# A two-layer transformer trunk with mixed attention and grouped expert routing

A Trainium2 kernel in raw Bass, and a series of changes to it. Each change is traced through the code, then its result is given.

The kernel keeps 256 tokens in `x_sb` and runs two layers, each an attention mixer of eight jobs followed by a mixture of 16 experts. The sync engine streams weights into the six units of `ring`, the tensor engine does all matmuls and transposes into eight PSUM banks, the scalar engine does exponentials, logarithms, squares and copies, the vector engine does the remaining arithmetic, and the Pool engine builds constants once. `route` writes `n_turns` (16 or 64), and each engine but Pool loads it and runs one expert turn per count, with `take` and `give` selecting up to 64 tokens and `take`, `give`, `hid` and their like overlaid on `qkT`. Ordering comes from semaphores, most of them made once per layer, and an engine orders its own dependent instructions with `own` or by waiting on a semaphore that it raised itself.

## The inputs

The reference program's inputs, by name, type and shape:

~~~text
x: float32 [1, 256, 1024]
norm_mix_g: float32 [2, 1024]
norm_ffn_g: float32 [2, 1024]
ab_w_in: float32 [1, 1024, 3072]
a_q_gain: float32 [1, 64]
a_k_gain: float32 [1, 64]
a_lam_q1: float32 [1, 64]
a_lam_k1: float32 [1, 64]
a_lam_q2: float32 [1, 64]
a_lam_k2: float32 [1, 64]
a_subln_g: float32 [1, 128]
ab_w_out: float32 [1, 1024, 1024]
c_w_in: float32 [1, 1024, 3088]
c_b_f: float32 [1, 16]
c_q_gain: float32 [1, 64]
c_k_gain: float32 [1, 64]
c_w_out: float32 [1, 1024, 1024]
moe_w_group: float32 [2, 1024, 4]
moe_b_group: float32 [2, 4]
moe_w_router: float32 [2, 1024, 16]
moe_b_router: float32 [2, 16]
moe_w_gate: float32 [2, 16, 1024, 1024]
moe_w_up: float32 [2, 16, 1024, 1024]
moe_w_down: float32 [2, 16, 1024, 1024]
~~~

## The kernel

This version passes the check below. Parts that the changes do not touch are left out, as marked.

~~~python
import math
from contextlib import ExitStack
from types import SimpleNamespace
import concourse.bass as bass
from concourse import mybir
F32 = mybir.dt.float32
BF16 = mybir.dt.bfloat16
I32 = mybir.dt.int32
ALU = mybir.AluOpType
ACT = mybir.ActivationFunctionType
AX_X = mybir.AxisListType.X
P = 128
D = 1024
T = 256
NT = T // P
NC = D // P
HALF = D // 2
SUB = NC // 2
COLS = 512
UNITS = 6
UNIT = SUB * D
HD = 64
A_HEADS, B_HEADS, C_HEADS = 4, 8, 16
JOBS = 8
N_GROUPS, PER_GROUP = 4, 4
N_EXPERTS = N_GROUPS * PER_GROUP
NR = N_GROUPS + N_EXPERTS
SLOTS = 64
ROUNDS = T // SLOTS
EPS = 1e-6
NEG = -1e30
SW = 3 * P
LAYERS = 2
LAM_INIT = 0.8 - 0.6 * math.exp(-0.3 * 0)
STEPS = 2 * UNITS
SCALE = HD ** -0.5
EVEN_UNITS = [("norm", 0), ("norm", 4), ("v", 0), ("scaled", 8), ("plain", 12), ("v", HALF)]
ODD_UNITS = [("norm", 0), ("norm", 4), ("norm", 8), ("norm", 12), ("v", 0), ("v", HALF)]
PLAN = [EVEN_UNITS, ODD_UNITS]
EVEN_SIGNALS = [
    "b_ln",
    "o_squared", "o_sumsq",
    "sub_spread", "sub_applied",
]
ODD_SIGNALS = [
    "pt_dve",
    "forget_psum", "forget_abs", "forget_ln", "cum_ready",
]
SIGNALS = [
    "squares_summed",
    "rsq_in",
    "rsq_guess",
    "hn_ready",
    "ht_psum",
    "ht_ready",
    "proj_psum",
    "proj_out",
    "squared",
    "sumsq_psum",
    "root_done",
    "root_spread",
    "root_applied",
    "scores_psum",
    "max_ready",
    "exp_done",
    "p_ready",
    "t_psum",
    "pt_act",
    "o_psum",
    "o_ready",
    "out_psum",
    "x_mixed",
    "logits_psum", "logits_T", "logits2_psum", "logits_ready",
    "rt_shift", "rt_exp", "rt_gap", "rt_gap_exp", "chosen", "rank_psum", "slots_ready",
    "acc_seeded",
    "take_ready",
    "gathered",
    "xt_ready",
    "gate_exp", "gate_plus", "gate_inv", "gate_act", "hid_ready",
    "give_ready",
    "giveT_psum", "giveT_ready", "hidT_psum", "hidT_ready", "y_ready", "scattered",
    "moe_out",
]
def trunk(nc, x, norm_mix_g, norm_ffn_g, ab_w_in, a_q_gain, a_k_gain, a_lam_q1, a_lam_k1, a_lam_q2,
          a_lam_k2, a_subln_g, ab_w_out, c_w_in, c_b_f, c_q_gain, c_k_gain, c_w_out, moe_w_group,
          moe_b_group, moe_w_router, moe_b_router, moe_w_gate, moe_w_up, moe_w_down, out):
    with ExitStack() as ctx:
        def sb(name, shape, dt=F32):
            return ctx.enter_context(nc.sbuf_tensor(name, shape, dt))
        def sem(name):
            return ctx.enter_context(nc.semaphore(name))
        ring = sb("ring", [P, UNITS, UNIT])
        w_out_sb = sb("w_out_sb", [P, NC, D])
        x_sb = sb("x_sb", [P, NT, D])
        hn = sb("hn", [P, NT, D])
        oT = hn[:, :, :].rearrange("p a (b t) -> p (a b) t", t=T)
        hT = sb("hT", [P, NC, T])
        o_squares = hT[:, 0:A_HEADS, :]
# ... lines 99 to 136 left out
        root_y = sb("root_y", [P, T])
        root_t = root_ln
        nmax = sb("nmax", [P, 2, 4])
        rsum = sb("rsum", [P, 2, 4])
        rinv = sb("rinv", [P, 2, 4])
        forget = [probs_flat[0:96, T * i:T * (i + 1)] for i in range(5)]
        cum = [sb(f"cum{i}", [96, T], BF16) for i in range(3)]
        cum_pos = sb("cum_pos", [96, T], BF16)
        cum_neg = sb("cum_neg", [96, T], BF16)
        logT = probs_flat[0:NR, 0:T]
        v_flat = v_sb[:, :, :].rearrange("p a b -> p (a b)")
        lg = v_flat[:, 0:NT * NR].rearrange("p (t n) -> p t n", t=NT)
        rt = v_flat[:, 64:64 + 14 * NT * 4].rearrange("p (k t n) -> p k t n", k=14, t=NT)
        picked = v_flat[:, 192:224].rearrange("p (t g e) -> p t g e", t=NT, g=N_GROUPS)
        chosen_f = v_flat[:, 224:256].rearrange("p (t e) -> p t e", t=NT)
        weight_of = v_flat[:, 256:256 + NT * (ROUNDS * N_EXPERTS + 1)].rearrange("p (t e) -> p t e", t=NT)
        chosen_bf = sb("chosen_bf", [P, NT, N_EXPERTS], BF16)
        most = sb("most", [P, 2])
        slot_of = sb("slot_of", [P, NT, ROUNDS * N_EXPERTS + 1])
        n_turns = sb("n_turns", [P, LAYERS], I32)
        qk_flat = qkT[:, :, :].rearrange("p a b -> p (a b)")
        xT = qk_flat[:, 0:512].rearrange("p (c s) -> p c s", c=NC)
        take = qk_flat[:, 512:768].rearrange("p (t s) -> p t s", t=NT)
        give = qk_flat[:, 768:1024].rearrange("p (t s) -> p t s", t=NT)
        giveT = qk_flat[:, 1024:1280]
        gate_e = qk_flat[:, 1536:2048]
        sig = qk_flat[:, 2048:2560]
        hid = qk_flat[:, 2560:3072]
        hidT = qk_flat[:, 3072:3584].rearrange("p (s t) -> p s t", s=SUB)
        y_sb = qk_flat[:, 3584:4096]
        bank = [ctx.enter_context(nc.psum_tensor(f"bank{i}", [P, COLS], F32)) for i in range(8)]
        ACC, GATE, UP, Y, MISC = bank[0:4], bank[4], bank[5], bank[6], bank[7]
        O_BANK, SUM_BANK = bank[6], bank[7]
        pool_step = sem("pool_step")
        consts_made = sem("consts_made")
        act_step = sem("act_step")
        dve_step = sem("dve_step")
        x_loaded = sem("x_loaded")
        params_loaded = sem("params_loaded")
        router_loaded = sem("router_loaded")
        forget_loaded = sem("forget_loaded")
        forget_zeroed = sem("forget_zeroed")
        tables_made = sem("tables_made")
        lam_sums = sem("lam_sums")
        lam_exp = sem("lam_exp")
        out_stored = sem("out_stored")
        wout_loaded = sem("wout_loaded")
        layers = []
        for i in range(LAYERS):
            s = SimpleNamespace(**{name: sem(f"{name}_{i}")
                                   for name in SIGNALS + (ODD_SIGNALS if i else EVEN_SIGNALS)})
            s.unit_loaded = [sem(f"unit_loaded_{i}_{u}") for u in range(UNITS)]
            s.unit_used = [sem(f"unit_used_{i}_{u}") for u in range(UNITS)]
            layers.append(s)
        CONSTS = 16
        PARAMS = 16 * 25
        ROUTER, FORGET, WIN = 16 * 8, 16 * 9, 16 * 2
        w_in = [ab_w_in[0], c_w_in[0]]
        w_out = [ab_w_out[0], c_w_out[0]]
        norm_steps = [sum(2 for k, _ in units if k == "norm") for units in PLAN]
        SUBLN = 4
        def is_b(layer, job):
            return layer == 0 and job >= A_HEADS
        def rows(w):
            return w.rearrange("(h p s) n -> h p s n", h=2, s=SUB)
        def win_view(u):
            return ring[:, u, :].rearrange("p (c n) -> p c n", c=NC)
        def expert_rhs(u, s, half):
            return ring[:, u, s * D + HALF * half:s * D + HALF * (half + 1)]
        def maps_before(layer, job):
            return job + max(0, job - A_HEADS) if layer == 0 else 2 * job
        def roots_before(layer, which):
            names = ("mix", "qk", "sub", "ffn") if layer == 0 else ("mix", "qk", "ffn")
            return names.index(which) + 1
        def spread(column, shape):
            return column.to_broadcast(shape)
        def by_chunk(t, h, s):
            return hn[:, t, HALF * h:HALF * (h + 1)].rearrange("p (q s) -> p s q", s=SUB)[:, s, :]
        def gains(table, layer, h, n):
            g = table[:, layer, SUB * h:SUB * (h + 1)]
            return g.rearrange("p (c a) -> p c a", a=1).to_broadcast([P, SUB, n])
        def map_cols(i):
            return slice(0, P) if i == 0 else slice(P, SW)
        block = ctx.enter_context(nc.Block())
        @block.sync
        def _(sp):
            for t in range(NT):
                sp.dma_start(x_sb[:, t, :], x[0, t * P:(t + 1) * P, :]).then_inc(x_loaded, 16)
            def load_win(layer, u):
                for h in range(2):
                    sp.dma_start(win_view(u)[:, SUB * h:SUB * (h + 1), :],
                                 rows(w_in[layer])[h, :, :, COLS * u:COLS * (u + 1)]
                                 ).then_inc(layers[layer].unit_loaded[u], 16)
            def load_wout(layer):
                sp.dma_start(w_out_sb[:, :, :], w_out[layer].rearrange("(c p) n -> p c n", p=P)
                             ).then_inc(wout_loaded, 16)
            def load_unit(layer, u, e):
                w = (moe_w_gate, moe_w_up, moe_w_down)[u // 2][layer]
                src = w[bass.ds(e, 1)].rearrange("e (h p s) n -> (e h) p (s n)", h=2, s=SUB)[u % 2]
                sp.dma_start(ring[:, u, :], src).then_inc(layers[layer].unit_loaded[u], 16)
            for u in range(UNITS):
                load_win(0, u)
            load_wout(0)
            for layer in range(LAYERS):
                s = layers[layer]
                for u in range(UNITS):
                    sp.wait_ge(s.proj_psum, 2 * u + 2)
                    load_unit(layer, u, 0)
                if layer + 1 < LAYERS:
                    sp.wait_ge(s.out_psum, 4)
                    load_wout(layer + 1)
                sp.wait_ge(s.slots_ready, 1)
                turns = sp.value_load(n_turns[0:1, layer:layer + 1], min_val=N_EXPERTS,
                                      max_val=ROUNDS * N_EXPERTS)
                with sp.Fori(1, turns) as v:
                    for u in range(UNITS):
                        sp.wait_ge(s.unit_used[u], v)
                        sp.nop(nofuse=True)
                        load_unit(layer, u, v & (N_EXPERTS - 1))
                if layer + 1 < LAYERS:
                    for u in range(UNITS):
                        sp.wait_ge(s.unit_used[u], turns)
                        load_win(layer + 1, u)
            for q in range(4):
                sp.wait_ge(layers[-1].moe_out, q + 1)
                t, h = q // 2, q % 2
                sp.dma_start(out[0, t * P:(t + 1) * P, HALF * h:HALF * (h + 1)],
                             x_sb[:, t, HALF * h:HALF * (h + 1)]).then_inc(out_stored, 16)
            sp.wait_ge(out_stored, 64)
        @block.gpsimd
        def _(pool):
            steps = [0]
            def own(ins):
                steps[0] += 1
                ins.then_inc(pool_step, 1)
                pool.wait_ge(pool_step, steps[0])
            made_before = [0]
            def made(ins):
                made_before[0] += 1
                ins.then_inc(consts_made, 1)
                pool.wait_ge(consts_made, made_before[0])
            def select(out_ap, in_ap, pattern, cmp, base, mult, fill):
                return pool.affine_select(out=out_ap, in_=in_ap, pattern=pattern, compare_op=cmp,
                                          fill=fill, base=base, channel_multiplier=mult)
            own(pool.memset(ident[:, :], 0.0))
            made(select(ident[:, :], ident[:, :], [[-1, P]], ALU.not_equal, 0, 1, 1.0
                   ))
            own(pool.memset(ident_bf[:, :], 0.0))
            made(select(ident_bf[:, :], ident_bf[:, :], [[-1, P]], ALU.not_equal, 0, 1, 1.0
                   ))
            own(pool.memset(slide[:, :], 0.0))
            made(pool.memset(slide[0:HD, 30:31], 1.0))
            made(pool.memset(slide[HD:P, 31:32], 1.0))
            own(pool.memset(slide_all[:, :], 0.0))
            made(pool.memset(slide_all[:, 31:32], 1.0))
            made(pool.iota(dist[:, 0:P], [[-1, P]], base=0, channel_multiplier=1,
                      allow_small_or_imprecise_dtypes=True))
            made(pool.iota(dist[:, P:SW], [[-1, T]], base=P, channel_multiplier=1,
                      allow_small_or_imprecise_dtypes=True))
            own(pool.memset(mask_causal[:, :], 0.0))
            made(select(mask_causal[:, 0:P], mask_causal[:, 0:P], [[-1, P]], ALU.is_ge, 0, 1, NEG
                   ))
            made(select(mask_causal[:, 2 * P:SW], mask_causal[:, 2 * P:SW], [[-1, P]], ALU.is_ge, 0, 1,
                   NEG))
            own(pool.memset(mask_strict[:, :], 0.0))
            made(select(mask_strict[:, 0:P], mask_strict[:, 0:P], [[1, P]], ALU.is_gt, 0, -1, NEG
                   ))
            made(select(mask_strict[:, 2 * P:SW], mask_strict[:, 2 * P:SW], [[1, P]], ALU.is_gt, 0, -1,
                   NEG))
            own(pool.memset(neg_ones[:, :], -1.0))
            made(select(neg_from[:, :], neg_ones[:, :], [[-1, P]], ALU.is_ge, 0, 1, 0.0
                   ))
            own(pool.memset(ones_bf[:, :], 1.0))
            made(select(before_bf[:, :], ones_bf[:, :], [[1, P]], ALU.is_gt, 0, -1, 0.0
                   ))
            made(select(strict[:, :], ones_bf[:, :], [[1, P]], ALU.is_gt, 0, -1, 0.0
                   ))
            made(pool.iota(slot_id[:, :, :], [[0, 2], [1, SLOTS]], base=0, channel_multiplier=0,
                      allow_small_or_imprecise_dtypes=True))
            own(pool.memset(sel_head[:, :], 0.0))
            for g in range(3):
                part = sel_head[32 * g:32 * (g + 1), :]
                last = select(part, part, [[-1, C_HEADS]], ALU.not_equal, 0, 1, 1.0)
                own(last)
            made(pool.iota(desc4[:, :], [[-1, 4]], base=4, channel_multiplier=0,
                      allow_small_or_imprecise_dtypes=True))
        @block.scalar
        def _(act):
            def load(dst, src):
                act.dma_start(dst, src).then_inc(params_loaded, 16)
            for i in range(LAYERS):
                for g, dst in ((norm_mix_g, gain_mix), (norm_ffn_g, gain_ffn)):
                    for h in range(2):
                        load(dst[:, i, SUB * h:SUB * (h + 1)],
                             g[i].rearrange("(h p s) -> h p s", h=2, s=SUB)[h])
            for i, (q, k) in enumerate(((a_q_gain, a_k_gain), (c_q_gain, c_k_gain))):
                for j, g in enumerate((q, k)):
                    for m in range(2):
                        load(g_qk[HD * m:HD * (m + 1), i, j:j + 1], g[0].rearrange("(p a) -> p a", a=1))
            load(g_sub[:, :], a_subln_g[0].rearrange("(p a) -> p a", a=1))
            for j, g in enumerate((a_lam_q1, a_lam_k1, a_lam_q2, a_lam_k2)):
# ... lines 338 to 355 left out
            def own(ins):
                steps[0] += 1
                ins.then_inc(act_step, 1)
                act.wait_ge(act_step, steps[0])
            def sum_squares(s, t):
                act.activation(hn[:, t, :], x_sb[:, t, :], ACT.Square,
                               accum_out=ssq[:, t:t + 1]).then_inc(s.squares_summed, 1)
            def root_guess(s, n, r, c):
                act.wait_ge(s.rsq_in, n)
                own(act.activation(root_ln[0:r, 0:c], root_x[0:r, 0:c], ACT.Ln))
                act.activation(root_y[0:r, 0:c], root_ln[0:r, 0:c], ACT.Exp, scale=-0.5
                               ).then_inc(s.rsq_guess, 1)
            def slots_free(layer, j):
                s = layers[layer]
                if j >= 2 and is_b(layer, j - 2):
                    act.wait_ge(s.o_psum, j - 1)
                elif j >= 2:
                    act.wait_ge(s.t_psum, maps_before(layer, j - 1))
            def exponentials(layer, j):
                s = layers[layer]
                for m in range(2):
                    slot = 2 * (j % 2) + m
                    if is_b(layer, j):
                        act.wait_ge(s.scores_psum, 2 * j + m + 1)
                        if j >= 2 and is_b(layer, j - 2):
                            act.wait_ge(s.t_psum, maps_before(layer, j - 1))
                        elif j >= 2:
                            act.wait_ge(s.o_psum, j - 1)
                        z = pT[:, slot, :]
                        own(act.activation(z, bank[2 + slot][:, 0:SW], ACT.Abs))
                        own(act.activation(z, z, ACT.Exp, scale=-1.0))
                        act.activation(z, z, ACT.Ln, bias=1.0).then_inc(s.b_ln, 1)
                        continue
                    act.wait_ge(s.max_ready, 2 * j + m + 1)
                    if m == 0:
                        slots_free(layer, j)
                    b = bank[2 + slot]
                    for i in range(NT):
                        k = 2 * m + i
                        last = act.activation(probs[:, slot, map_cols(i)], b[:, map_cols(i)], ACT.Exp,
                                              bias=nmax[:, j % 2, k:k + 1],
                                              accum_out=rsum[:, j % 2, k:k + 1])
                    last.then_inc(s.exp_done, 1)
            def second(layer, j):
                s = layers[layer]
                if is_b(layer, j):
                    slots_free(layer, j)
                    for m in range(2):
                        slot = 2 * (j % 2) + m
                        act.wait_ge(s.t_psum, maps_before(layer, j) + m + 1)
                        act.activation(probs[:, slot, :], bank[2 + slot][:, 0:SW], ACT.Exp
                                       ).then_inc(s.exp_done, 1)
                    return
                act.wait_ge(s.t_psum, maps_before(layer, j) + 1)
                if j >= 2:
                    act.wait_ge(s.o_psum, j - 1)
                act.activation(pT[:, 2 * (j % 2), :], bank[0][:, 0:SW], ACT.Copy).then_inc(s.pt_act, 1)
            def output(layer, j):
                s = layers[layer]
                act.wait_ge(s.o_psum, j + 1)
                act.activation(oT[:, j, :], O_BANK[:, 0:T], ACT.Copy).then_inc(s.o_ready, 1)
                if layer == 0 and j < A_HEADS:
                    act.wait_ge(s.o_ready, j + 1)
                    act.activation(o_squares[:, j, :], oT[:, j, :], ACT.Square
                                   ).then_inc(s.o_squared, 1)
            for layer in range(LAYERS):
                s = layers[layer]
                for t in range(NT):
                    if layer == 0:
                        act.wait_ge(x_loaded, 16 * NT)
                    else:
                        act.wait_ge(layers[layer - 1].moe_out, 4)
                    sum_squares(s, t)
                root_guess(s, roots_before(layer, "mix"), P, NT)
                if layer == 0:
                    act.wait_ge(lam_sums, 1)
                    act.activation(lam_s[:, 2:4], lam_s[:, 0:2], ACT.Exp).then_inc(lam_exp, 1)
                done = 0
                for j in range(STEPS):
                    kind, first = PLAN[layer][j // 2]
                    if kind == "norm":
                        act.wait_ge(s.proj_out, j + 1)
                        if done >= 2:
                            act.wait_ge(s.sumsq_psum, done - 1)
                        c = first + 2 * (j % 2)
                        act.activation(squares[done % 2],
                                       qkT[:, c:c + 2, :].rearrange("p a b -> p (a b)"), ACT.Square
                                       ).then_inc(s.squared, 1)
                        done += 1
                root_guess(s, roots_before(layer, "qk"), 32, T)
                if layer == 1:
                    act.wait_ge(s.forget_abs, 1)
                    own(act.activation(forget[2], forget[1], ACT.Exp, scale=-1.0))
                    act.activation(forget[3], forget[2], ACT.Ln, bias=1.0).then_inc(s.forget_ln, 1)
                for i in range(JOBS + 2):
                    if layer == 0 and i == SUBLN + 3:
# ... lines 452 to 456 left out
                    if i >= 2:
                        output(layer, i - 2)
                act.wait_ge(s.x_mixed, 4)
                for t in range(NT):
                    sum_squares(s, t)
                root_guess(s, roots_before(layer, "ffn"), P, NT)
                act.wait_ge(s.rt_shift, 1)
                act.activation(rt[:, 2], rt[:, 1], ACT.Exp).then_inc(s.rt_exp, 1)
                act.wait_ge(s.rt_gap, 1)
                act.activation(rt[:, 12, :, 1:2], rt[:, 12, :, 0:1], ACT.Exp).then_inc(s.rt_gap_exp, 1)
                act.wait_ge(s.slots_ready, 1)
                turns = act.value_load(n_turns[0:1, layer:layer + 1], min_val=N_EXPERTS,
                                       max_val=ROUNDS * N_EXPERTS)
                with act.Fori(0, turns) as v:
                    act.wait_ge(s.unit_used[1], v + 1)
                    act.activation(gate_e, GATE[:, :], ACT.Exp, scale=-1.0).then_inc(s.gate_exp, 1)
                    act.wait_ge(s.giveT_psum, v + 1)
                    act.activation(giveT, GATE[:, 0:T], ACT.Copy).then_inc(s.giveT_ready, 1)
                    act.wait_ge(s.unit_used[5], v + 1)
                    act.activation(y_sb, Y[:, :], ACT.Copy).then_inc(s.y_ready, 1)
        @block.vector
        def _(dve):
            steps = [0]
            def own(ins):
                steps[0] += 1
                ins.then_inc(dve_step, 1)
                dve.wait_ge(dve_step, steps[0])
            ts, tt, stt = nc.vector.tensor_scalar, nc.vector.tensor_tensor, nc.vector.scalar_tensor_tensor
            def root(s, n, src, r, c, count):
                xs, ys, tmp = root_x[0:r, 0:c], root_y[0:r, 0:c], root_t[0:r, 0:c]
                ts(xs, src, 1.0 / count, EPS, ALU.mult, ALU.add).then_inc(s.rsq_in, 1)
                dve.wait_ge(s.rsq_guess, n)
                own(stt(tmp, xs, -0.5, ys, ALU.mult, ALU.mult))
                own(tt(tmp, tmp, ys, ALU.mult))
                return stt(ys, tmp, 1.5, ys, ALU.add, ALU.mult)
# ... lines 492 to 567 left out
            def third(layer, j):
                s = layers[layer]
                if layer == 0:
                    return
                dve.wait_ge(s.t_psum, maps_before(layer, j) + 2)
                if j >= 2:
                    dve.wait_ge(s.o_psum, j - 1)
                nc.vector.tensor_copy(pT[:, 2 * (j % 2) + 1, :], bank[1][:, 0:SW]).then_inc(s.pt_dve, 1)
            def forget_gate(s):
# ... lines 577 to 590 left out
                for g in range(3):
                    r = slice(32 * g, 32 * (g + 1))
                    nc.vector.tensor_copy(cum_pos[r, :], cum[g][r, :])
                    last = ts(cum_neg[r, :], cum[g][r, :], -1.0, None, ALU.mult)
                last.then_inc(s.cum_ready, 1)
            def first_of(row_max, values, out_ap):
                own(tt(rt[:, 3], values, spread(row_max, [P, NT, 4]), ALU.is_equal))
                d = desc4[:, :].rearrange("p (a k) -> p a k", a=1).to_broadcast([P, NT, 4])
                own(tt(rt[:, 4], rt[:, 3], d, ALU.mult))
                own(nc.vector.tensor_reduce(rt[:, 5, :, 0:1], rt[:, 4], AX_X, ALU.max))
                own(tt(out_ap, d, spread(rt[:, 5, :, 0:1], [P, NT, 4]), ALU.is_equal))
            def route(layer):
                s = layers[layer]
                reduce = nc.vector.tensor_reduce
                dve.wait_ge(s.logits_psum, 1)
                ts(logT, Y[0:NR, 0:T], b_rt[:, layer:layer + 1], None, ALU.add
                   ).then_inc(s.logits_T, 1)
                dve.wait_ge(s.logits2_psum, 1)
                own(nc.vector.tensor_copy(lg[:, :, :], MISC[:, 0:NT * NR].rearrange(
                    "p (t n) -> p t n", t=NT)))
# ... lines 611 to 613 left out
                tt(rt[:, 1], groups, spread(rt[:, 0, :, 0:1], [P, NT, 4]), ALU.subtract
                   ).then_inc(s.rt_shift, 1)
                first_of(rt[:, 0, :, 0:1], groups, rt[:, 6])
                in_group = rt[:, 6].rearrange("p t (g a) -> p t g a", a=1).to_broadcast(
# ... lines 618 to 627 left out
                tt(rt[:, 12, :, 0:1], rt[:, 8, :, 1:2], rt[:, 8, :, 0:1], ALU.subtract
                   ).then_inc(s.rt_gap, 1)
                dve.wait_ge(s.rt_exp, 1)
                own(reduce(rt[:, 13, :, 0:1], rt[:, 2], AX_X, ALU.add))
                dve.wait_ge(s.rt_gap_exp, 1)
                own(stt(rt[:, 13, :, 1:2], rt[:, 12, :, 1:2], 1.0, rt[:, 13, :, 0:1], ALU.add, ALU.mult))
                own(nc.vector.reciprocal(rt[:, 13, :, 2:3], rt[:, 13, :, 1:2]))
                own(tt(rt[:, 13, :, 3:4], rt[:, 13, :, 2:3], rt[:, 12, :, 1:2], ALU.mult))
                own(tt(rt[:, 3], rt[:, 9], spread(rt[:, 13, :, 2:3], [P, NT, 4]), ALU.mult))
                own(tt(rt[:, 4], rt[:, 11], spread(rt[:, 13, :, 3:4], [P, NT, 4]), ALU.mult))
                own(tt(rt[:, 3], rt[:, 3], rt[:, 4], ALU.add))
                own(tt(rt[:, 4], rt[:, 9], rt[:, 11], ALU.add))
                for t in range(NT):
                    def over_groups(value):
                        return value[:, t:t + 1, :].to_broadcast([P, N_GROUPS, PER_GROUP])
                    tt(chosen_f[:, t].rearrange("p (g e) -> p g e", g=N_GROUPS), in_group[:, t],
                       over_groups(rt[:, 4]), ALU.mult)
                    last = tt(weight_of[:, t, 0:N_EXPERTS].rearrange("p (g e) -> p g e", g=N_GROUPS),
                              in_group[:, t], over_groups(rt[:, 3]), ALU.mult)
                own(last)
                nc.vector.tensor_copy(chosen_bf[:, :, :], chosen_f[:, :, :]).then_inc(s.chosen, 1)
                for r in range(1, ROUNDS):
                    nc.vector.tensor_copy(weight_of[:, :, N_EXPERTS * r:N_EXPERTS * (r + 1)],
                                          weight_of[:, :, 0:N_EXPERTS])
                nc.vector.tensor_copy(weight_of[:, :, ROUNDS * N_EXPERTS:], weight_of[:, :, 0:1])
                dve.wait_ge(s.rank_psum, 1)
                own(stt(picked[:, :, :, :].rearrange("p t g e -> p t (g e)"),
                        Y[:, 0:NT * N_EXPERTS].rearrange("p (t e) -> p t e", t=NT), 1.0,
                        chosen_f[:, :, :], ALU.add, ALU.mult))
                for r in range(ROUNDS):
                    last = ts(slot_of[:, :, N_EXPERTS * r:N_EXPERTS * (r + 1)],
                              picked[:, :, :, :].rearrange("p t g e -> p t (g e)"),
                              -1.0 - SLOTS * r, None, ALU.add)
                own(last)
                own(reduce(most[:, 0:1], Y[:, NT * N_EXPERTS:(NT + 1) * N_EXPERTS], AX_X, ALU.max))
                own(ts(most[:, 1:2], most[:, 0:1], float(SLOTS), float((ROUNDS - 1) * N_EXPERTS),
                       ALU.is_gt, ALU.mult))
                ts(n_turns[:, layer:layer + 1], most[:, 1:2], float(N_EXPERTS), None, ALU.add
                   ).then_inc(s.slots_ready, 1)
            own(nc.vector.memset(wf3[:, :, :], 0.0))
            nc.vector.memset(b_f[:, :], 0.0).then_inc(forget_zeroed, 1)
            nc.vector.memset(slot_of[:, :, ROUNDS * N_EXPERTS:], -1.0).then_inc(forget_zeroed, 1)
            for layer in range(LAYERS):
                s = layers[layer]
# ... lines 672 to 676 left out
                for j in range(STEPS):
                    kind, at = PLAN[layer][j // 2]
                    dve.wait_ge(s.proj_psum, j + 1)
                    if kind == "v":
                        dst = v_sb[:, j % 2, at:at + COLS]
# ... lines 682 to 684 left out
                    if kind == "scaled":
                        ts(dst, bank[j % 2][:, :], SCALE, None, ALU.mult).then_inc(s.proj_out, 1)
                    else:
                        nc.vector.tensor_copy(dst, bank[j % 2][:, :]).then_inc(s.proj_out, 1)
                    if j == norm_steps[layer]:
                        dve.wait_ge(s.sumsq_psum, norm_steps[layer])
                        root(s, roots_before(layer, "qk"), SUM_BANK[0:32, 0:T], 32, T, HD
                             ).then_inc(s.root_done, 1)
                    first_spread = STEPS - 2
                    if j >= first_spread:
                        for g in range(applied, min(spreads, applied + 4)):
                            dve.wait_ge(s.root_spread, g + 1)
                            is_k = 1 if 2 * g >= spreads else 0
                            q2 = qkT[:, 2 * g:2 * g + 2, :].rearrange("p a b -> p (a b)")
                            stt(q2, q2, g_qk[:, layer, is_k:is_k + 1], bank[2 + g % 4][:, :],
                                ALU.mult, ALU.mult).then_inc(s.root_applied, 1)
                            applied = g + 1
                if layer == 1:
                    forget_gate(s)
                for i in range(JOBS + 2):
                    if layer == 0 and i == SUBLN + 3:
                        dve.wait_ge(s.o_sumsq, SUBLN)
                        root(s, roots_before(layer, "sub"), SUM_BANK[0:32, 0:T], 32, T, P
                             ).then_inc(s.root_done, 1)
                    b_now = i < JOBS and is_b(layer, i)
                    if i < JOBS and not b_now:
# ... lines 711 to 716 left out
                if layer == 0:
                    for g in range(2):
                        dve.wait_ge(s.sub_spread, g + 1)
                        o2 = oT[:, 2 * g:2 * g + 2, :].rearrange("p a b -> p (a b)")
                        stt(o2, o2, g_sub[:, :], bank[g][:, :], ALU.mult, ALU.mult
                            ).then_inc(s.sub_applied, 1)
                for q in range(4):
                    dve.wait_ge(s.out_psum, q + 1)
                    xq = x_sb[:, q // 2, HALF * (q % 2):HALF * (q % 2 + 1)]
                    tt(xq, bank[2 + q][:, :], xq, ALU.add).then_inc(s.x_mixed, 1)
                if layer == 0:
                    dve.wait_ge(router_loaded, ROUTER)
                normalise(layer, "ffn", gain_ffn)
                route(layer)
                def make_take(n):
                    for t in range(NT):
                        last = ts(take[:, t, :], slot_id[:, :, :].rearrange("p a b -> p (a b)"),
                                  slot_of[:, t, bass.ds(n, 1)], None, ALU.is_equal)
                    last.then_inc(s.take_ready, 1)
                def make_give(n):
                    for t in range(NT):
                        last = ts(give[:, t, :], slot_id[:, :, :].rearrange("p a b -> p (a b)"),
                                  slot_of[:, t, bass.ds(n, 1)], weight_of[:, t, bass.ds(n, 1)],
                                  ALU.is_equal, ALU.mult)
                    last.then_inc(s.give_ready, 1)
                def leave_gathered():
                    for h, b in enumerate((MISC, Y)):
                        last = tt(xT[:, SUB * h:SUB * (h + 1), :],
                           b[:, :].rearrange("p (c t) -> p c t", c=SUB)[:, :, 0:SLOTS],
                           gains(gain_ffn, layer, h, SLOTS), ALU.mult)
                    last.then_inc(s.xt_ready, 1)
                dve.wait_ge(s.slots_ready, 1)
                turns = dve.value_load(n_turns[0:1, layer:layer + 1], min_val=N_EXPERTS,
                                       max_val=ROUNDS * N_EXPERTS)
                make_take(0)
                make_give(0)
                dve.wait_ge(s.gathered, 1)
                leave_gathered()
                with dve.Fori(0, turns) as v:
                    make_take(v + 1)
                    dve.wait_ge(s.gate_exp, v + 1)
                    ts(sig, gate_e, 1.0, None, ALU.add).then_inc(s.gate_plus, 1)
                    dve.wait_ge(s.gate_plus, v + 1)
                    nc.vector.reciprocal(sig, sig).then_inc(s.gate_inv, 1)
                    dve.wait_ge(s.gate_inv, v + 1)
                    tt(sig, GATE[:, :], sig, ALU.mult).then_inc(s.gate_act, 1)
                    dve.wait_ge(s.gate_act, v + 1)
                    dve.wait_ge(s.unit_used[3], v + 1)
                    tt(hid, UP[:, :], sig, ALU.mult).then_inc(s.hid_ready, 1)
                    dve.wait_ge(s.gathered, v + 2)
                    leave_gathered()
                    dve.wait_ge(s.giveT_psum, v + 1)
                    make_give(v + 1)
                    dve.wait_ge(s.hidT_psum, v + 1)
                    nc.vector.tensor_copy(hidT, MISC[:, :].rearrange("p (s t) -> p s t", s=SUB)
                                          ).then_inc(s.hidT_ready, 1)
                dve.wait_ge(s.scattered, turns)
                for q in range(4):
                    nc.vector.tensor_copy(x_sb[:, q // 2, HALF * (q % 2):HALF * (q % 2 + 1)],
                                          ACC[q][:, :]).then_inc(s.moe_out, 1)
        @block.tensor
        def _(pe):
            mm = nc.tensor.matmul
            def tokens_across(s, n):
                for g in range(4):
                    t, h = g // 2, g % 2
                    pe.wait_ge(s.hn_ready, NT * n + t + 1)
                    for c in range(SUB):
                        last = nc.tensor.transpose(bank[2 + g][:, P * c:P * (c + 1)],
                                                   by_chunk(t, h, c), ident[:, :])
                    last.then_inc(s.ht_psum, 1)
            def scores(layer, j):
                s = layers[layer]
# ... lines 790 to 794 left out
                if j >= 2:
                    pe.wait_ge(s.exp_done, 2 * (j - 1))
                if is_b(layer, j):
                    for m in range(2):
# ... lines 799 to 801 left out
                    for m in range(2):
                        r = slice(HD * m, HD * (m + 1))
                        mm(banks[m][:, T:SW], qkT[r, ck, P:T], qkT[r, cq, P:T], start=False,
                           stop=False, skip_group_check=True).then_inc(s.scores_psum, 1)
                    return
                for m in range(2):
# ... lines 808 to 821 left out
                for i in range(NT):
                    for m in range(2):
# ... lines 824 to 827 left out
                        if i == NT - 1:
                            last.then_inc(s.scores_psum, 1)
            def across(layer, j):
                s = layers[layer]
# ... lines 832 to 873 left out
            def sub_sum(s, j):
                pe.wait_ge(s.o_squared, j + 1)
                mm(SUM_BANK[0:32, 0:T], slide_all[:, 31 - j:63 - j], o_squares[:, j, :],
                   start=(j == 0), stop=(j == SUBLN - 1)).then_inc(s.o_sumsq, 1)
# ... lines 878 to 883 left out
                def spread_roots(g0, g1):
                    for g in range(g0, g1):
                        if g >= 4:
                            pe.wait_ge(s.root_applied, g - 3)
                        for c in range(2):
                            for m in range(2):
                                k = 2 * (2 * g + c) + m
                                last = mm(bank[2 + g % 4][HD * m:HD * (m + 1), T * c:T * (c + 1)],
                                          ident[0:32, k:k + 1].to_broadcast([32, HD]),
                                          root_y[0:32, :], start=True, stop=True)
                        last.then_inc(s.root_spread, 1)
# ... lines 895 to 994 left out
                def gather():
                    for c in range(NC):
                        b = MISC if c < SUB else Y
                        k = c % SUB
                        for t in range(NT):
                            last = mm(b[:, P * k:P * (k + 1)], by_chunk(t, c // SUB, k),
                                      take[:, t, :], start=(t == 0), stop=(t == NT - 1))
                    last.then_inc(s.gathered, 1)
                def two_halves(b, left, units):
                    for h, u in enumerate(units):
                        pe.wait_ge(s.unit_loaded[u], v * 16 + (WIN + 16))
                        for k in range(SUB):
                            for half in range(2):
                                last = mm(b[SLOTS * half:SLOTS * (half + 1), :], left(h, k),
                                          expert_rhs(u, k, half), start=(h == 0 and k == 0),
                                          stop=(h == 1 and k == SUB - 1))
                        last.then_inc(s.unit_used[u], 1)
                    return last
# ... lines 1013 to 1044 left out
INPUTS = ["x", "norm_mix_g", "norm_ffn_g", "ab_w_in", "a_q_gain", "a_k_gain", "a_lam_q1", "a_lam_k1",
# ... lines 1046 to 1048 left out
def kernel(**inputs):
# ... lines 1050 to 1054 left out
    for name in INPUTS:
        a = np.ascontiguousarray(inputs[name])
        arrays[f"in_{name}"] = a
        args.append(nc.dram_tensor(f"in_{name}", a.shape, mybir.dt.from_np(a.dtype),
                                   kind="ExternalInput").ap())
    args.append(nc.dram_tensor("out_0", (1, T, D), F32, kind="ExternalOutput").ap())
# ... lines 1061 to 1064 left out
~~~

## The check

Each version is built for the chip and then run in the instruction-level simulator with its race detector on. The run must end, and the outputs must be finite and agree with the reference within bounds. A version can fail by a data race (a PSUM bank conflict among them), a semaphore race, a deadlock, NaN or inf, wrong values, a read of memory that it has not written, or a refusal by the build. The simulator fills memory that was never written with NaN and refuses most reads of bytes that still belong to an earlier tile.

## Change 1, to the kernel above

~~~diff
--- before.py
+++ after.py
@@ -749,11 +749,16 @@
                 turns = dve.value_load(n_turns[0:1, layer:layer + 1], min_val=N_EXPERTS,
                                        max_val=ROUNDS * N_EXPERTS)
                 make_take(0)
-                make_give(0)
                 dve.wait_ge(s.gathered, 1)
                 leave_gathered()
                 with dve.Fori(0, turns) as v:
                     make_take(v + 1)
+                    dve.wait_ge(s.giveT_psum, v)
+                    for t in range(NT):
+                        last = ts(give[:, t, :], slot_id[:, :, :].rearrange("p a b -> p (a b)"),
+                                  slot_of[:, t, bass.ds(v, 1)], weight_of[:, t, bass.ds(v, 1)],
+                                  ALU.is_equal, ALU.mult)
+                    last.then_inc(s.give_ready, 1)
                     dve.wait_ge(s.gate_exp, v + 1)
                     ts(sig, gate_e, 1.0, None, ALU.add).then_inc(s.gate_plus, 1)
                     dve.wait_ge(s.gate_plus, v + 1)
~~~

This change removes the `make_give(0)` ahead of the loop and builds `give` for turn `v` near the top of each turn after a wait on `giveT_psum`, keeping `make_give(v + 1)` later in the turn. Two things are to be checked: whether each `give_ready` count the tensor engine waits for stands for one finished `give`, and whether no write to `give` can overlap a transpose that reads it.

`make_give` ends in `last.then_inc(s.give_ready, 1)`, and the new block does too. In the kernel above, one raise before the loop and one per turn make count k stand for `give` of turn k - 1. Now turn 0 raises counts 1 and 2 for columns 0 and 1, and turn 1 raises 3 for column 1 again and 4 for column 2. Counts 2 and 3 stand for the same `give`.

`make_give(v + 1)` runs late in turn v, and turn v + 1 rewrites `give[:, 0, :]` at its top. Between them lie a wait on `hidT_psum`, which concerns `hid`, written before the late `give`, and a wait for `giveT_psum` at v + 1, already met before it. No vector-engine line waits on `give_ready`. The Trainium skill's page "VectorE: DVE Perf Modes" says the gap after a Vector op is no data-visibility fence, so the two writes into `qkT` are unordered. Both write column v + 1's values, so this pair alone would leave a chip the same bytes; the check still counts it as a race.

Verdict: it fails with a data race.

Result: the version failed with a data race.

~~~text
RaceCondition: Single-core race (core 0)
WRITE(qkT) without proper synchronization with prior op WRITE(qkT) which is DVE instruction #183, but this WRITE is only synchronized with DVE instructions through #182.
Prior Instruction I-1078 : DVE TensorScalarPtr out=[dt.float32@qkT_set+768:[[4096, 128], [1, 128]]] in=[dt.float32@slot_id_set:[[128, 128], [1, 128]], dt.float32@slot_of_set:R[DVE_tmp_1029][[130, 128], [1, 1]], dt.float32@v_sb_set:R[DVE_tmp_1083][[2048, 128], [1, 1]]] op0=AluOpType.is_equal reverse0=False op1=AluOpType.mult reverse1=False apply_transpose=False is_tensor_scalar_addr=False is_scalar_tensor_tensor=False is_tensor_tensor_scan=False negate_second_output=False 
[cut]
~~~

## Change 2, to the kernel above

~~~diff
--- before.py
+++ after.py
@@ -745,7 +745,6 @@
                            b[:, :].rearrange("p (c t) -> p c t", c=SUB)[:, :, 0:SLOTS],
                            gains(gain_ffn, layer, h, SLOTS), ALU.mult)
                     last.then_inc(s.xt_ready, 1)
-                dve.wait_ge(s.slots_ready, 1)
                 turns = dve.value_load(n_turns[0:1, layer:layer + 1], min_val=N_EXPERTS,
                                        max_val=ROUNDS * N_EXPERTS)
                 make_take(0)
~~~

This change removes the vector engine's own wait on `slots_ready` between `route(layer)` and the `value_load` of `n_turns`. Two things are to be checked: whether the write of `n_turns` that raises `slots_ready` has landed before the vector engine's `value_load` reads it, and whether the `slot_of` columns read by `make_take(0)` and `make_give(0)` are complete by then.

The last instruction of `route` is the `ts` into `n_turns[:, layer:layer + 1]` with `.then_inc(s.slots_ready, 1)`. It is not wrapped in `own`, so up to the `value_load` `slots_ready` alone tells of its completion. The definitions of `make_take`, `make_give` and `leave_gathered` emit nothing where they stand, so the next vector-engine instruction is `dve.value_load(n_turns[0:1, layer:layer + 1], ...)`, which reads that cell. The last wait before it, from `own` on `most[:, 1:2]`, covers the vector engine's work only up to the instruction ahead of the `n_turns` write. The waits on `slots_ready` in the scalar and sync blocks hold those engines only. The Trainium skill's page "VectorE: DVE Perf Modes" reports a `[P,1]` result read stale by the next op when no semaphore stands between them. The read of `n_turns` races with its write.

`slot_of` is filled by four `ts` closed by `own(last)`, and two more `own` waits follow. Column 0 of `weight_of` is closed by an earlier `own(last)`. Both are complete. The raced value is `turns`, so the vector engine's trip count need not match the other engines'.

Verdict: it fails with a data race.

Result: the version failed with a data race.

~~~text
RaceCondition: Single-core race (core 0)
READ(n_turns) without proper synchronization with prior op WRITE(n_turns) which is DVE instruction #168, but this READ is only synchronized with DVE instructions through #167.
Prior Instruction I-1003 : DVE TensorScalarPtr wait:S[dve_step]>=68 out=[dt.int32@n_turns_set:[[2, 128], [1, 1]]] in=[dt.float32@most_set+1:[[2, 128], [1, 1]], 16] op0=AluOpType.add reverse0=False op1=AluOpType.bypass reverse1=False apply_transpose=False is_tensor_scalar_addr=False is_scalar_tensor_tensor=False is_tensor_tensor_scan=False negate_second_output=False  update:S[slots_ready_0]++1
Current Instruction I-1005 : DVE TensorLoad out=[R[DVE_tmp_load_n_turns_1004]] in=[dt.int32@n_turns_set:[[2, 1], [1, 1]]] 
~~~

## Change 3, to the kernel above

~~~diff
--- before.py
+++ after.py
@@ -649,7 +649,6 @@
                 for r in range(1, ROUNDS):
                     nc.vector.tensor_copy(weight_of[:, :, N_EXPERTS * r:N_EXPERTS * (r + 1)],
                                           weight_of[:, :, 0:N_EXPERTS])
-                nc.vector.tensor_copy(weight_of[:, :, ROUNDS * N_EXPERTS:], weight_of[:, :, 0:1])
                 dve.wait_ge(s.rank_psum, 1)
                 own(stt(picked[:, :, :, :].rearrange("p t g e -> p t (g e)"),
                         Y[:, 0:NT * N_EXPERTS].rearrange("p (t e) -> p t e", t=NT), 1.0,
@@ -733,12 +732,6 @@
                         last = ts(take[:, t, :], slot_id[:, :, :].rearrange("p a b -> p (a b)"),
                                   slot_of[:, t, bass.ds(n, 1)], None, ALU.is_equal)
                     last.then_inc(s.take_ready, 1)
-                def make_give(n):
-                    for t in range(NT):
-                        last = ts(give[:, t, :], slot_id[:, :, :].rearrange("p a b -> p (a b)"),
-                                  slot_of[:, t, bass.ds(n, 1)], weight_of[:, t, bass.ds(n, 1)],
-                                  ALU.is_equal, ALU.mult)
-                    last.then_inc(s.give_ready, 1)
                 def leave_gathered():
                     for h, b in enumerate((MISC, Y)):
                         last = tt(xT[:, SUB * h:SUB * (h + 1), :],
@@ -749,11 +742,16 @@
                 turns = dve.value_load(n_turns[0:1, layer:layer + 1], min_val=N_EXPERTS,
                                        max_val=ROUNDS * N_EXPERTS)
                 make_take(0)
-                make_give(0)
                 dve.wait_ge(s.gathered, 1)
                 leave_gathered()
                 with dve.Fori(0, turns) as v:
                     make_take(v + 1)
+                    dve.wait_ge(s.giveT_psum, v)
+                    for t in range(NT):
+                        last = ts(give[:, t, :], slot_id[:, :, :].rearrange("p a b -> p (a b)"),
+                                  slot_of[:, t, bass.ds(v, 1)], weight_of[:, t, bass.ds(v, 1)],
+                                  ALU.is_equal, ALU.mult)
+                    last.then_inc(s.give_ready, 1)
                     dve.wait_ge(s.gate_exp, v + 1)
                     ts(sig, gate_e, 1.0, None, ALU.add).then_inc(s.gate_plus, 1)
                     dve.wait_ge(s.gate_plus, v + 1)
@@ -765,8 +763,6 @@
                     tt(hid, UP[:, :], sig, ALU.mult).then_inc(s.hid_ready, 1)
                     dve.wait_ge(s.gathered, v + 2)
                     leave_gathered()
-                    dve.wait_ge(s.giveT_psum, v + 1)
-                    make_give(v + 1)
                     dve.wait_ge(s.hidT_psum, v + 1)
                     nc.vector.tensor_copy(hidT, MISC[:, :].rearrange("p (s t) -> p s t", s=SUB)
                                           ).then_inc(s.hidT_ready, 1)
~~~

This change drops `make_give` and the last-column copy of `weight_of`, and builds `give` once per turn at the top of the loop behind a wait on `giveT_psum`. Two things are to be checked: whether the `give_ready` and `giveT_psum` waits let every turn proceed without `give` being overwritten while read, and whether every `weight_of` column indexed by `v` has been written.

The new block raises `give_ready` once per turn, so turn v raises count v + 1 for its own `give`, the number that `make_give(0)` and `make_give(v + 1)` gave before. Turn 0 waits for `giveT_psum` at 0, which holds at once, and count 1 precedes the wait on `gate_exp`. Turn v waits for count v, the transposes of turn v - 1, whose `give` was announced at the top of that turn. The scalar engine reads the gate product from `GATE` before it copies `giveT` from the same bank, so a turn's transposed `give` is wanted only after its gate. No circle forms. `giveT_psum` at v also means that the old `give` was both written and read before the new write starts.

`dve.Fori(0, turns)` with `turns` 16 or 64 keeps v at 63 or below. Columns 0 to 15 of `weight_of` come from the `tt`, and the copies for r = 1 to 3 fill 16 to 63. All are issued before the instruction that raises `slots_ready`, which the vector engine awaits. The dropped copy filled only column 64, which nothing reads now.

Verdict: it passes the check.

Result: the version passed the check.

## Change 4, on top of change 3

~~~diff
--- before.py
+++ after.py
@@ -149,10 +149,10 @@
         rt = v_flat[:, 64:64 + 14 * NT * 4].rearrange("p (k t n) -> p k t n", k=14, t=NT)
         picked = v_flat[:, 192:224].rearrange("p (t g e) -> p t g e", t=NT, g=N_GROUPS)
         chosen_f = v_flat[:, 224:256].rearrange("p (t e) -> p t e", t=NT)
-        weight_of = v_flat[:, 256:256 + NT * (ROUNDS * N_EXPERTS + 1)].rearrange("p (t e) -> p t e", t=NT)
+        weight_of = v_flat[:, 256:384].rearrange("p (t e) -> p t e", t=NT)
         chosen_bf = sb("chosen_bf", [P, NT, N_EXPERTS], BF16)
         most = sb("most", [P, 2])
-        slot_of = sb("slot_of", [P, NT, ROUNDS * N_EXPERTS + 1])
+        slot_of = sb("slot_of", [P, NT, ROUNDS * N_EXPERTS + 2])
         n_turns = sb("n_turns", [P, LAYERS], I32)
         qk_flat = qkT[:, :, :].rearrange("p a b -> p (a b)")
         xT = qk_flat[:, 0:512].rearrange("p (c s) -> p c s", c=NC)
@@ -415,8 +415,10 @@
                 act.wait_ge(s.o_psum, j + 1)
                 act.activation(oT[:, j, :], O_BANK[:, 0:T], ACT.Copy).then_inc(s.o_ready, 1)
                 if layer == 0 and j < A_HEADS:
+                    if j >= 2:
+                        act.wait_ge(s.o_sumsq, j - 1)
                     act.wait_ge(s.o_ready, j + 1)
-                    act.activation(o_squares[:, j, :], oT[:, j, :], ACT.Square
+                    act.activation(pT[:, 2 * (j % 2) + 1, 0:T], oT[:, j, :], ACT.Square
                                    ).then_inc(s.o_squared, 1)
             for layer in range(LAYERS):
                 s = layers[layer]
~~~

This change narrows `weight_of` by one column per token tile, widens `slot_of` by one, and has `output` write its squares into `pT` slots behind a wait on `o_sumsq`. Two things are to be checked: whether the matmul in `sub_sum` reads the buffer that the Square activation writes, and whether each `pT` slot is free of other readers and writers when the squares go in.

The Square activation now writes `pT[:, 2 * (j % 2) + 1, 0:T]`, while `sub_sum` still feeds `o_squares[:, j, :]`, a view of `hT`, to its matmul. `o_squared` is still raised, so the matmul sums what earlier use left in `hT`. That fault lies in values.

Jobs 0 to 3 put their squares into slots 1, 3, 1 and 3. In layer 0 `is_b` holds from job 4, and `exponentials` builds job 4's `z = pT[:, slot, :]` in slots 0 and 1 once `o_psum` reaches 3, then hands each over with `b_ln`. Job 6, the next user of these slots, waits for `t_psum` at `maps_before(layer, 5)`, which is 6. Until then slot 1 belongs to job 4. `output(layer, 2)` is released by the same `o_psum` of 3, with `o_sumsq` at 1 and `o_ready` at 3, and none of these follows the use of job 4's `z`. Job 2's squares therefore go into slot 1 unordered with the work that `b_ln` releases there. This race in `pT` is met during the jobs, before any output exists.

Verdict: it fails with a data race.

Result: the version failed with a data race.

~~~text
RaceCondition: Single-core race (core 0)
WRITE(pT) without proper synchronization with prior op WRITE(pT) which is DVE instruction #87, but this WRITE is only synchronized with DVE instructions through #84.
Prior Instruction I-854 : DVE TensorScalarPtr wait:S[b_ln_0]>=2 out=[dt.float32@pT_set+384:[[1536, 128], [1, 384]]] in=[dt.float32@bank3_set:[[512, 128], [1, 384]], 0, dt.float32@pT_set+384:[[1536, 128], [1, 384]]] op0=AluOpType.max reverse0=False op1=AluOpType.add reverse1=False apply_transpose=False is_tensor_scalar_addr=False is_scalar_tensor_tensor=True is_tensor_tensor_scan=False negate_second_output=False  update:S[dve_step]++1
[cut]
~~~

## Change 5, on top of change 3

~~~diff
--- before.py
+++ after.py
@@ -149,10 +149,10 @@
         rt = v_flat[:, 64:64 + 14 * NT * 4].rearrange("p (k t n) -> p k t n", k=14, t=NT)
         picked = v_flat[:, 192:224].rearrange("p (t g e) -> p t g e", t=NT, g=N_GROUPS)
         chosen_f = v_flat[:, 224:256].rearrange("p (t e) -> p t e", t=NT)
-        weight_of = v_flat[:, 256:256 + NT * (ROUNDS * N_EXPERTS + 1)].rearrange("p (t e) -> p t e", t=NT)
+        weight_of = v_flat[:, 256:384].rearrange("p (t e) -> p t e", t=NT)
         chosen_bf = sb("chosen_bf", [P, NT, N_EXPERTS], BF16)
         most = sb("most", [P, 2])
-        slot_of = sb("slot_of", [P, NT, ROUNDS * N_EXPERTS + 1])
+        slot_of = sb("slot_of", [P, NT, ROUNDS * N_EXPERTS + 2])
         n_turns = sb("n_turns", [P, LAYERS], I32)
         qk_flat = qkT[:, :, :].rearrange("p a b -> p (a b)")
         xT = qk_flat[:, 0:512].rearrange("p (c s) -> p c s", c=NC)
~~~

This change gives `weight_of` exactly 64 columns per token tile and gives `slot_of` one more column than before. Two things are to be checked: whether every read and write of `weight_of` stays within its 64 columns, and whether every `slot_of` column that `make_take` can index is written before it is read.

`v_flat[:, 256:384]` holds 128 elements, and the rearrangement with `t=NT` gives two rows of 64. The `tt` in `route` writes `weight_of[:, t, 0:N_EXPERTS]`, columns 0 to 15. The copies for r = 1 to 3 write columns 16 to 31, 32 to 47 and 48 to 63. The only later reader is the block that builds `give` with `weight_of[:, t, bass.ds(v, 1)]`, and `n_turns` is 16 or 64, so v ends at 15 or 63. No access leaves the 64 columns. `chosen_f` ends at element 256, so nothing overlaps from below.

`slot_of` now has columns 0 to 65. Four rounds of `ts` in `route` write columns 0 to 63, closed by `own(last)`. Before the layers, `nc.vector.memset(slot_of[:, :, ROUNDS * N_EXPERTS:], -1.0)` has an open upper end, so it covers columns 64 and 65 of both token tiles. `make_take(v + 1)` reaches column 64 at most. Column 65 is written and never indexed. In column 64 the -1.0 matches no `slot_id` from 0 to 63, so the extra `take` is all zeros.

Verdict: it passes the check.

Result: the version passed the check.

## Change 6, to the kernel above

~~~diff
--- before.py
+++ after.py
@@ -318,8 +318,8 @@
                 part = sel_head[32 * g:32 * (g + 1), :]
                 last = select(part, part, [[-1, C_HEADS]], ALU.not_equal, 0, 1, 1.0)
                 own(last)
-            made(pool.iota(desc4[:, :], [[-1, 4]], base=4, channel_multiplier=0,
-                      allow_small_or_imprecise_dtypes=True))
+            pool.iota(desc4[:, :], [[-1, 4]], base=4, channel_multiplier=0,
+                      allow_small_or_imprecise_dtypes=True).then_inc(consts_made, 1)
         @block.scalar
         def _(act):
             def load(dst, src):
~~~

This change issues the final `iota` into `desc4` with a plain increment of `consts_made`, without the wait on the Pool engine that `made` adds. Two things are to be checked: whether the `consts_made` total that other engines wait for still implies that `desc4` and all earlier constants have landed, and whether no later Pool instruction depends on the removed wait.

`consts_made` is raised once for each `made` call: `ident`, `ident_bf`, `slide` twice, `slide_all`, `dist` twice, `mask_causal` twice, `mask_strict` twice, `neg_from`, `before_bf`, `strict` and `slot_id` make 15. The final `iota` adds one by its own `.then_inc(consts_made, 1)`, so the total stays 16, equal to `CONSTS`. Each earlier `made` waits for its own count, and each `own` waits on `pool_step`, the three selects into `sel_head` included. All of these have landed when the `iota` into `desc4` is issued. The increment rides on the `iota` itself, and the Trainium skill's "GPSIMD Engine Reference" says a Pool instruction completes only when all eight cores are done, with written data landed in SBUF. Count 16 thus covers `desc4` and every earlier constant.

The `iota` is the last line of the Pool block; `@block.scalar` follows. It takes no SBUF input, and no Pool instruction comes after it to read or overwrite `desc4`. The removed wait held back only the end of the Pool engine's own queue.

Verdict: it passes the check.

Result: the version passed the check.
